# A change to a kernel

A Trainium2 kernel in raw Bass. Each change is traced through the code before it is run; then its result is given, and at the end why.

## The inputs

From the reference program:

~~~python
D_MODEL = 1024
BATCH = 1
SEQ = 256
DEPTH = 2
N_CONV_LAYERS = DEPTH // 2
N_MLA_LAYERS = DEPTH - N_CONV_LAYERS
CONV_WIDTH = 3
V_HEAD_DIM = 128
N_HEADS = D_MODEL // V_HEAD_DIM
QK_NOPE_DIM = 128
QK_ROPE_DIM = 64
KV_LORA_RANK = D_MODEL // 4
Q_LORA_RANK = 3 * D_MODEL // 8
D_FF = -(-8 * D_MODEL // (3 * 256)) * 256
ROPE_THETA = 10000.0
RMS_EPS = 1e-6
Q_BLOCK = 128
DEPTH_2 = 1
EPS = 1e-6
GRID_W = 64
D_MIX = D_MODEL
GLA_HEADS = 4
GLA_DK = 64
GLA_DV = 128
GLA_KEY_WIDTH = GLA_HEADS * GLA_DK
GLA_WIDTH = GLA_HEADS * GLA_DV
GLA_GATE_RANK = 16
GLA_GATE_NORM = 16.0
GLA_CHUNK = 64
ATT_HEADS = 8
ATT_KV_HEADS = 2
ATT_HEAD_DIM = 64
ATT_WIDTH = ATT_HEADS * ATT_HEAD_DIM
ATT_KV_WIDTH = ATT_KV_HEADS * ATT_HEAD_DIM
N_GROUPS = 8
EXPERTS_PER_GROUP = 8
N_EXPERTS = N_GROUPS * EXPERTS_PER_GROUP
TOP_K = 2
D_EXPERT = 512
MOE_BLOCK = 128
D_IN = 2336
_drawn_inputs = setup_inputs
def setup_inputs(seed=0):
    out = dict(first_inputs(seed))
    for name, value in second_inputs(seed + 1).items():
        if name != "x":
            out[name + "_2"] = value
    return out
def setup_inputs(seed=0):
    import zlib
    import numpy as np
    out = dict(_drawn_inputs(seed))
    spreads = {}
    factors = {'conv_ffn_norm_g': 3.571,
     'kv_norm_g': 6.471,
     'kv_latent_norm_g': 5.748,
     'mla_norm_g': 8.0,
     'mla_q_norm_g': 8.0,
     'mla_ffn_norm_g': 3.34,
     'gla_up_fwd_bias_2': 3.766,
     'gla_up_bwd_bias_2': 4.036,
     'gla_out_gain_2': 4.461,
     'q_norm_gain_2': 3.543,
     'k_norm_gain_2': 4.444,
     'att_out_gain_2': 4.831,
     'norm2_gain_2': 2.947,
     'b_group_2': 8.0,
     'b_expert_2': 7.219,
     'final_gain_2': 2.826}
    for name, (base, spread) in spreads.items():
        noise = np.random.default_rng([zlib.crc32(name.encode()), seed]).standard_normal(out[name].shape)
        drawn = base * np.exp(spread * noise) if base else spread * noise
        out[name] = __import__('jax').numpy.asarray(drawn.astype(out[name].dtype))
    for name, factor in factors.items():
        out[name] = (out[name] * factor).astype(out[name].dtype)
    return out
~~~

## The kernel

This version passes the check below. Parts that the changes do not touch are left out, as marked.

~~~python
import concourse.bass as bass
from concourse import mybir
import numpy as np
F32 = mybir.dt.float32
F32R = mybir.dt.float32r
I32 = mybir.dt.int32
U32 = mybir.dt.uint32
ALU = mybir.AluOpType
ACT = mybir.ActivationFunctionType
AX = mybir.AxisListType.X
P = 128
T = 256
TT = T // P
D = 1024
KD = D // P
EPS = 1e-6
DFF = 2816
JC = D // 256
JF = DFF // 256
# ... lines 20 to 32 left out
QUAD = P // CAP
BIG_NEG = -3.0e38
# ... lines 35 to 41 stand in the diff
U_CONV = 0
N_CONV = 4 * JC
U_FFN1 = U_CONV + N_CONV
N_FFN = 3 * JF
U_MLA = U_FFN1 + N_FFN
N_MLA = 14
U_FFN2 = U_MLA + N_MLA
U_WIN = U_FFN2 + N_FFN
N_WIN = 10
U_WOUT = U_WIN + N_WIN
U_MOE = U_WOUT + 4
# ... lines 53 to 55 left out
for _name, _n in (("conv_norm", 8), ("conv_w", 24), ("ffn1_norm", 8), ("kv_norm", 8), ("mla_norm", 8),
                  ("ffn2_norm", 8), ("norm1", 8), ("kv_latent", 2), ("q_norm", 3), ("att_out", 4),
                  ("up_f_bias", 2), ("up_b_bias", 2), ("gla_out", 1), ("final_norm", 8), ("norm2", 8)):
    ROWS[_name] = _at
    _at += _n
NROWS = _at
# ... lines 62 to 68 stand in the diff
NCONST = _at
N_EYE = CONST["iota"][0]
def shape_constants():
    c = np.zeros((P, NCONST), np.float32)
    def put(name, a):
        at, n = CONST[name]
        c[:, at:at + n] = a
    p = np.arange(P)
    put("ident", np.eye(P))
    put("iota", np.arange(64)[None, :] + 0 * p[:, None])
    put("before", p[:, None] < p[None, :])
    put("ones", 1.0)
    tri = np.where(p[None, :] <= p[:, None], 0.0, BIG_NEG)
    put("causal", np.concatenate([tri, np.zeros((P, P)), tri], axis=1))
# ... lines 83 to 89 stand in the diff
        row, col = (t // 64).astype(np.float32), (t % 64).astype(np.float32)
        ang = np.concatenate([row[:, None] * inv, col[:, None] * inv], axis=1).astype(np.float32)
        at = CONST["ax_cos"][0] + 32 * tt
        c[:, at:at + 32] = np.cos(ang)
        at = CONST["ax_sin"][0] + 32 * tt
        c[:, at:at + 32] = np.sin(ang)
    freq = np.float32(10000.0) ** (-np.arange(0, 64, 2, dtype=np.float32) / np.float32(64))
    put("freq", freq[None, :] + 0 * p[:, None])
    put("half", -0.5)
    return c
def program(nc, a, consts_d, out):
    sems, chained = {}, {}
    def s(name):
        name = chained.get(name, name)
        if name not in sems:
            sems[name] = nc.alloc_semaphore(name)
        return sems[name]
    stages = {}
    for kind, runs in (
# ... lines 109 to 122 left out
        base = 0
        for tag, n in runs:
            stages[f"{tag}_{kind}"] = (f"all_{kind}", base)
            base += n
    for sem, runs in (
# ... lines 128 to 130 left out
        base = 0
        for tag, n in runs:
            stages[tag], chained[tag] = (sem, base), sem
            base += n
    def mark(name, n):
        sem, base = stages.get(name, (name, 0))
        return s(sem), base + n
    def sb(name, shape, dt=F32):
# ... lines 139 to 152 stand in the diff
    assert nc.lookup_mloc(wr).addr + 4 * KD * (NG + NE) >= behind + 4 * D
# ... lines 154 to 167 stand in the diff
          for q, name in enumerate(("oT_hi", "oT_lo"))]
    def const(name):
        at, n = CONST[name]
        return cst[:, at:at + n]
    ident = const("ident")
    def col(name, i=0):
        return pcol[:, ROWS[name] + i:ROWS[name] + i + 1]
    def wk(at, n):
        assert at + n <= WORK
        return work[:, at:at + n]
    def bank(b, n=512, at=0):
        return ps[:, b, at:at + n]
    def num(u, i=None):
        return u if i is None else i * RAW + u
    def load(sp, u, unit, i=None):
        src, n = unit
        if u >= RAW:
            sp.wait_ge(s("raw_read"), num(u - RAW + 1, i))
        sp.dma_start(raw[:, u % RAW, 0:n], src).then_inc(s(f"raw_full{u % RAW}"), 16)
    def load_pair(sp, q, unit):
        if q < 2:
# ... lines 189 to 240 stand in the diff
        return pe.matmul(out_ap, stat_lo, mov_hi, start=False, stop=last, skip_group_check=True)
    def keep_busy(pe, n, b):
        for _ in range(n):
            pe.matmul(bank(b), zeros[:, :], zeros[:, None, :].broadcast_to([P, 4, P]), start=True, stop=True, skip_group_check=True)
    def by_channel(pe, u, out_bank, x, i=None, ready=None, halves=False):
        if halves:
            pe.wait_ge(s("first_lo"), 1)
        else:
            unit_ready(pe, u, i)
        hi, lo = weights(u, KD, 256)
        for f in range(2):
            for k in range(KD):
                if halves and f == 0 and k == KD // 2:
                    unit_ready(pe, u, i)
                if ready is not None and f == 0 and k % 2 == 0:
                    pe.wait_ge(*mark(ready, k // 2 + 1))
                last = passes(pe, bank(out_bank, T, f * T), hi[:, k, f * P:(f + 1) * P], lo[:, k, f * P:(f + 1) * P],
                              x[0][:, k, :], x[1][:, k, :], k == 0, k == KD - 1)
        last.then_inc(s("used"), 1)
    def by_token(pe, u, outs, x, chunks, k, c, n, first, last_unit, cols=None, i=None, between=None, ready=None, tiles=range(TT)):
        unit_ready(pe, u, i)
        hi, lo = weights(u, k, c)
        for tt in tiles:
            for part in range(len(outs[tt])):
                for q, ch in enumerate(chunks):
                    if ready is not None and tt == 0 and part == 0 and q % 2 == 0:
                        pe.wait_ge(*mark(ready, ch // 2 + 1))
                    cs = slice(part * n, part * n + n) if cols is None else cols
                    last = passes(pe, outs[tt][part], x[0][:, ch, tt * P:(tt + 1) * P], x[1][:, ch, tt * P:(tt + 1) * P],
                                  hi[:, q, cs], lo[:, q, cs], first and q == 0, last_unit and q == len(chunks) - 1)
                if between is not None and (tt, part) in ((0, 1), (1, 0)):
                    last.then_inc(s("all_acc"), 1)
                    if tt:
                        between()
# ... lines 275 to 280 stand in the diff
            pe.wait_ge(*mark(f"{prev}_h", 3))
        for tt in range(TT):
            for part in range(2):
                pe.matmul(ACC[tt][part][:, 0:P], zeros[:, :], zeros[:, :], start=True, stop=False, skip_group_check=True)
# ... lines 285 to 287 left out
        return a[name][bass.ds(q, 1)].rearrange("a p n -> p (a n)"), a[name].shape[2]
    def conv_unit(kind, j):
# ... lines 290 to 299 stand in the diff
            size[4 * j + q] = UNIT
    for u in range(U_FFN1, U_MLA):
        size[u] = UNIT
    for q, (_, n) in enumerate(mla_units):
        size[U_MLA + q] = n
    for u in range(U_FFN2, U_WIN):
        size[u] = UNIT
    for q, (_, n) in enumerate(win_units):
        size[U_WIN + q] = n
    for q in range(4):
        size[U_WOUT + q] = UNIT
    def ahead_hi(act, u):
        split_hi(act, u + SPLIT, size[u + SPLIT])
    def ahead_lo(dve, u):
        split_lo(dve, u + SPLIT, size[u + SPLIT])
    zeros = sb("zeros", [P, P], F32R)
    sel = sb("sel", [P, TT, P])
# ... lines 317 to 334 left out
        for tt in range(TT):
# ... lines 336 to 339 left out
        pool.tensor_tensor(small[:, 4 + tt:5 + tt], small[:, 2 + tt:3 + tt], const("half")[:, 0:1], ALU.pow).then_inc(s("all_rstd"), 1)
    def norm_pool(pool, tag):
        for tt in range(TT):
# ... lines 343 to 350 left out
        for tt in range(TT):
# ... lines 352 to 354 left out
        for tt in range(TT):
# ... lines 356 to 374 left out
    def add_sums(dve, units_done, prev, split=None):
        for q in range(3):
            if split is not None and q % 2 == 0:
                last = lo_half(dve, split, q // 2)
                if q:
                    last.then_inc(s("raw_read"), 1)
# ... lines 381 to 391 left out
    def both_rstd_pool(pool, tag, at=4):
        pool.wait_ge(*mark(f"{tag}_mean", 1))
        pool.tensor_tensor(small[:, at:at + 2], small[:, 2:4], const("half")[:, 0:1].broadcast_to([P, 2]), ALU.pow).then_inc(s("all_rstd"), 1)
# ... lines 395 to 397 left out
        for tt in range(TT):
# ... lines 399 to 402 left out
        for tt in range(TT):
# ... lines 404 to 410 left out
    def operand_act(act, tag, psum_tag, banks, gain, dst, first=0, at=0, also=None):
        for b, (pb, n) in enumerate(banks):
            act.wait_ge(*mark(psum_tag, at + b + 1))
            if also is not None:
                act.wait_ge(*mark(also, b + 1))
            for q in range(n):
                k = first + 2 * b + q
                last = act.activation(dst[0][:, k, :], bank(pb, T, q * T), ACT.Copy, scale=gain(2 * b + q))
            last.then_inc(s("all_hi"), 1)
    def operand_dve(dve, tag, banks, gain, dst, first=0):
        for b, (pb, n) in enumerate(banks):
            dve.wait_ge(*mark(f"{tag}_hi", b + 1))
            for q in range(n):
                k = first + 2 * b + q
                last = dve.scalar_tensor_tensor(dst[1][:, k, :], bank(pb, T, q * T), gain(2 * b + q),
                                                dst[0][:, k, :].bitcast(F32), ALU.mult, ALU.subtract)
            last.then_inc(s("all_lo"), 1)
    NORM_BANKS = [(0, 2), (1, 2), (2, 2), (3, 2)]
# ... lines 429 to 437 left out
    def parameter_columns(pe, part, b):
# ... lines 439 to 443 left out
        pe.transpose(bank(b, n), work[0:n, ROW_AT + P * part:ROW_AT + P * part + P], ident[0:n, 0:n]).then_inc(s("pcol_T"), 1)
# ... lines 445 to 481 left out
    def conv_act(act):
# ... lines 483 to 488 left out
        for j in range(JC):
            u = conv_first_unit(j)
            def a_hi():
                act.wait_ge(s("cv_y"), 2 * j + 2)
                if j >= 2:
                    act.wait_ge(s("used"), conv_out_unit(j - 2) + 1)
                act.activation(aT_hi[:, j % 2].rearrange("p f t -> p (f t)"), wk(CV + 2048, 512), ACT.Copy)\
                    .then_inc(s("cv_ahi"), 1)
# ... lines 497 to 499 left out
            act.activation(wk(CV, 512), bank(conv_bank(j, 0)), ACT.Copy).then_inc(s("cv_c"), 1)
            ahead_hi(act, u)
            ahead_hi(act, u + 1)
            if j == JC - 1:
                a_hi()
            ahead_hi(act, u + 2)
            if j < JC - 1:
                a_hi()
            if j:
# ... lines 509 to 516 stand in the diff
        dve.tensor_copy(pcol[:, 0:N_FIRST], bank(7, N_FIRST)).then_inc(s("pcol"), 1)
        first_lo(dve)
        dve.wait_ge(s("pcol"), 1)
        operand_dve(dve, "cvx", NORM_BANKS, lambda k: col("conv_norm", k), xT)
        for u in range(1, SPLIT):
            split_lo(dve, u, size[u])
        dve_step(dve, dve.memset(wk(CV + 512, 2 * ZP), 0.0))
        for j in range(JC):
# ... lines 525 to 527 left out
            w = [[col("conv_w", 8 * tap + 2 * j + f) for tap in range(3)] for f in range(2)]
# ... lines 529 to 532 left out
            def a_lo():
                dve.wait_ge(s("cv_ahi"), j + 1)
                dve.tensor_tensor(aT_lo[:, j % 2].rearrange("p f t -> p (f t)"), wk(CV + 2048, 512),
                                  aT_hi[:, j % 2].rearrange("p f t -> p (f t)").bitcast(F32), ALU.subtract)\
                    .then_inc(s("cv_alo"), 1)
# ... lines 538 to 554 left out
            if j == ROWS_AT:
# ... lines 556 to 558 left out
                gain = pcol[:, ROWS["norm1"]:ROWS["norm1"] + KD]
                dve.tensor_tensor(gain, gain, pcol[:, ROWS["final_norm"]:ROWS["final_norm"] + KD], ALU.mult).then_inc(s("norm1_gain"), 1)
            if j == JC - 1:
                a_lo()
            ahead_lo(dve, u + 2)
            if j < JC - 1:
                a_lo()
            if 0 < j < JC - 1:
                ahead_lo(dve, u + 3)
# ... lines 568 to 573 stand in the diff
        other_rows(pe, prev, t)
        def up(u, parity, i=None, ready=None):
            by_channel(pe, u, 2 * parity, xT, i, ready)
            if ready is not None:
                clear_acc(pe, prev)
                rstd_rows_pe(pe, t, RB_BANK)
            by_channel(pe, u + 1, 2 * parity + 1, xT, i)
            if ready is not None:
                pe.wait_ge(s("rb"), rb_turns[t])
        def down(u, slot_j, jj, i=None, last_block=False):
            pe.wait_ge(s(f"{t}_alo"), jj)
            last = by_token(pe, u, ACC, (aT_hi[:, slot_j], aT_lo[:, slot_j]), [0, 1], 2, D, 512, False, last_block, i=i,
                            between=first_rows(pe, t, after) if last_block else None)
            last.then_inc(s("used"), 1)
        up(base, 0, ready=f"{t}x_lo")
        with pe.Fori(0, (JF - 1) // 2) as i:
            for q in range(2):
                up(base + 2 + 3 * q, (1 + q) % 2, i)
                down(base + 4 + 3 * q, q % 2, i * 2 + (1 + q), i)
        down(base + N_FFN - 1, (JF - 1) % 2, JF, last_block=True)
    def ffn_act(act, n, base, prev, gain):
        t = f"ffn{n}"
        squares_act(act, prev, t, 0)
        operand_act(act, f"{t}x", f"{t}_T", NORM_BANKS, gain, xT)
        squares_act(act, prev, t, 1)
        ahead_hi(act, base - 1)
        def gate(jj):
            act.wait_ge(s(f"{t}_g"), jj)
            act.activation(wk(FG, 512), wk(FG + 1024, 512), ACT.Silu).then_inc(s(f"{t}_silu"), 1)
        def a_hi(slot_j, jj, used, i=None):
            act.wait_ge(s(f"{t}_a"), jj)
            if used is not None:
                act.wait_ge(s("used"), num(used, i))
            act.activation(aT_hi[:, slot_j].rearrange("p f t -> p (f t)"), wk(FG + 512, 512), ACT.Copy)\
                .then_inc(s(f"{t}_ahi"), 1)
        ahead_hi(act, base)
# ... lines 610 to 623 stand in the diff
        operand_dve(dve, f"{t}x", NORM_BANKS, gain, xT)
        both_rstd_dve(dve, t)
        rstd_rows_dve(dve, t, 4)
        ahead_lo(dve, base - 1)
# ... lines 628 to 631 left out
        def gate(u, parity, jj0, i=None):
            dve.wait_ge(s("used"), num(u + 1, i))
            if jj0 is not None:
                dve.wait_ge(s(f"{t}_silu"), jj0)
            dve.tensor_tensor(two(wk(FG + 1024, 512)), two(bank(2 * parity)), rb2(2), ALU.mult).then_inc(s(f"{t}_g"), 1)
        def gated(u, parity, jj, jj0, i=None):
            dve.wait_ge(s("used"), num(u + 2, i))
            if jj0 is not None:
                dve.wait_ge(s(f"{t}_ahi"), jj0)
                dve.wait_ge(s(f"{t}_alo"), jj0)
            dve.tensor_tensor(two(wk(FG + 512, 512)), two(bank(2 * parity + 1)), rb2(2), ALU.mult).then_inc(s(f"{t}_u"), 1)
            dve.wait_ge(s(f"{t}_u"), jj)
            dve.wait_ge(s(f"{t}_silu"), jj)
            dve.tensor_tensor(wk(FG + 512, 512), wk(FG + 512, 512), wk(FG, 512), ALU.mult).then_inc(s(f"{t}_a"), 1)
        def a_lo(slot_j, jj):
            dve.wait_ge(s(f"{t}_ahi"), jj)
            dve.tensor_tensor(aT_lo[:, slot_j].rearrange("p f t -> p (f t)"), wk(FG + 512, 512),
                              aT_hi[:, slot_j].rearrange("p f t -> p (f t)").bitcast(F32), ALU.subtract)\
                .then_inc(s(f"{t}_alo"), 1)
        ahead_lo(dve, base)
# ... lines 652 to 666 stand in the diff
                                     small[:, first:first + count], 1.0 / width, EPS, ALU.mult, ALU.add)
        last.then_inc(s("all_mean"), 1)
# ... lines 669 to 678 left out
    CHL = (xT_hi, xT_lo)
# ... lines 680 to 688 left out
        for tt in range(TT):
# ... lines 690 to 716 left out
    def mla_pe(pe):
        u = U_MLA
        other_rows(pe, "ffn1", "mla")
        for q in range(2):
            by_token(pe, u + q, [[bank(4, QR)], [bank(5, QR)]], xS, range(4 * q, 4 * q + 4), 4, QR, QR,
                     q == 0, q == 1, ready="mlaq_lo").then_inc(s("used"), 1)
        def latents(q):
            by_token(pe, u + 2 + q, [[bank(6, 320)], [bank(7, 320)]], xT, range(4 * q, 4 * q + 4), 4, 320, 320,
                     q == 0, q == 1, ready="mlax_lo").then_inc(s("used"), 1)
# ... lines 726 to 820 left out
        for tt in range(TT):
# ... lines 822 to 829 left out
        for half in range(2):
# ... lines 831 to 853 left out
    def mla_act(act):
# ... lines 855 to 875 left out
        def queries_read(done, first, heads, b):
            act.wait_ge(*done)
            act.activation(wk(QN + T * first, T * heads), ps[:, b:b + heads // 2, :].rearrange("p b n -> p (b n)"), ACT.Copy).then_inc(s("qn_read"), 1)
        def keys_read(q, b):
            act.wait_ge(s("keys"), q + 1)
            act.activation(wk(KN + 1024 * q, 1024), ps[:, b:b + 2, :].rearrange("p b n -> p (b n)"), ACT.Copy).then_inc(s("kn_read"), 1)
        def rotated_read(half):
            act.wait_ge(s("qpe_T"), half + 1)
            act.activation(wk(QPT + 512 * half, 512), bank(half), ACT.Copy).then_inc(s("qpt"), 1)
        def head(t):
# ... lines 886 to 894 left out
            if 1 <= t <= HEADS:
# ... lines 896 to 899 left out
                act.activation(wk(PT + 384 * (v % 2), 384), bank(2, 384), ACT.Copy).then_inc(s("pt_read"), 1)
            if t >= 2:
                v = t - 2
                act.wait_ge(s("att"), v + 1)
                act.activation(xT_hi[:, v, :], bank(3, T, T * (v % 2)), ACT.Copy).then_inc(s("at_hi"), 1)
# ... lines 905 to 908 left out
        act.activation(wk(KPT, T), bank(3, T), ACT.Copy).then_inc(s("kpt"), 1)
# ... lines 910 to 912 left out
        for half in range(2):
# ... lines 914 to 931 left out
    def mla_dve(dve):
# ... lines 933 to 941 left out
        for tt in range(TT):
# ... lines 943 to 950 left out
        for tt in range(TT):
# ... lines 952 to 956 left out
        for tt in range(TT):
# ... lines 958 to 966 left out
        def values_read(unit, q):
            dve.wait_ge(s("used"), unit + 1)
# ... lines 969 to 1019 left out
        ahead_lo(dve, u + 11)
    GROW = 9216
# ... lines 1022 to 1028 stand in the diff
        for tt in range(TT):
            dve.tensor_tensor(h[:, tt, :], h[:, tt, :], wk(GROW, D), ALU.mult).then_inc(s("gained"), 1)
# ... lines 1031 to 1035 left out
        for tt in range(TT):
            dve.tensor_scalar(h[:, tt, :], h[:, tt, :], small[:, 4 + tt:5 + tt], None, ALU.mult).then_inc(s("normed_h"), 1)
        dve.wait_ge(*mark("n1_rstd", 1))
        dve_step(dve, dve.tensor_tensor(small[:, SCALES:SCALES + 2], small[:, 24:26], small[:, 4:6], ALU.mult))
        rstd_rows_dve(dve, "n1", SCALES)
# ... lines 1041 to 1047 stand in the diff
            act.activation(wk(D * tt, D), h[:, tt, :], ACT.Square, accum_out=small[:, 6 + tt:7 + tt]).then_inc(s("all_ssq"), 1)
    def end1_pool(pool):
        both_rstd_pool(pool, "end1")
        pool.wait_ge(*mark("n1_mean", 1))
        pool.tensor_tensor(small[:, 24:26], small[:, 22:24], const("half")[:, 0:1].broadcast_to([P, 2]), ALU.pow).then_inc(s("all_rstd"), 1)
    GQ, GK, GV, SG, ZT, QK, AV = 2048, 2560, 3072, 4096, 5120, 5632, 6912
# ... lines 1054 to 1062 left out
    REF = (CH // 2 - 1, CH // 2)
    LAST = (CH - 1, 0)
# ... lines 1065 to 1075 stand in the diff
        unit_ready(pe, u + 3)
        hi, lo = weights(u + 3, KD, 160)
# ... lines 1078 to 1093 stand in the diff
        halves(8, 4, 0)
        pe.wait_ge(s("qk"), 1)
# ... lines 1096 to 1101 left out
        for tt in range(TT):
# ... lines 1103 to 1130 left out
        for odd in (1, 0):
# ... lines 1132 to 1146 left out
        for tt in range(TT):
# ... lines 1148 to 1167 left out
        for tt in range(TT):
# ... lines 1169 to 1175 left out
    def win_act(act):
# ... lines 1177 to 1181 left out
        for tt in range(TT):
# ... lines 1183 to 1202 left out
        for tt in range(TT):
# ... lines 1204 to 1209 left out
        act.activation(wk(KT, T), bank(2, T), ACT.Copy).then_inc(s("akt"), 1)
# ... lines 1211 to 1217 left out
        for tt in range(TT):
# ... lines 1219 to 1225 left out
        for at, first, n in parts:
# ... lines 1227 to 1229 left out
        for at, first, n in parts:
# ... lines 1231 to 1237 left out
    def rope_tabs_pool(pool):
        pool.wait_ge(s("rowp"), 16 * 4)
        for kind in range(2):
            even, odd = (rowp[:, 64 * kind:64 * kind + 64].rearrange("p (c e) -> p c e", e=2)[:, :, e] for e in range(2))
# ... lines 1242 to 1256 left out
        for tt in range(TT):
# ... lines 1258 to 1262 left out
        for tt in range(TT):
# ... lines 1264 to 1346 left out
    def gla_states_dve(dve):
# ... lines 1348 to 1351 left out
        for q in range(3):
            for d in range(2):
                n = q + 1 if d == 0 else 2 - q
                m = n - 1 if d == 0 else n + 1
                for r in range(2):
# ... lines 1357 to 1359 left out
                    else:
                        prev = wk(A[(5, 8)[d]] + 256 * (m - 1 if d == 0 else m) + DV * r, DV)
                        at = A[2] + 512 * d + T * r + CH * m + LAST[d]
                        last = dve.scalar_tensor_tensor(dst, prev, work[:, at:at + 1], added(d, m, r), ALU.mult, ALU.add)
# ... lines 1364 to 1366 left out
    def gla_sum_dve(dve):
        dve.wait_ge(*mark("past_read", 1))
        dve.wait_ge(*mark("own", 1))
        for tt in range(TT):
            for par in range(2):
                o = lambda v: v.rearrange("p (r q c) -> p r q c", q=2, c=DV)[:, :, par, :]
# ... lines 1373 to 1381 stand in the diff
    def gqa_pe(pe):
        def scores(t):
            c, par = slot(t)
            rows = slice(64 * par, 64 * par + 64)
            for tt in range(TT):
                last = pe.matmul(bank(t % 2, T, T * tt), xw(QT, 1024)[rows, T * c + P * tt:T * c + P * tt + P],
                                 work[rows, KT:KT + T], start=True, stop=True, skip_group_check=True)
            last.then_inc(s("ascores"), 1)
        def turned(v):
            if v:
                pe.wait_ge(s("apt_read"), v)
            for kk in range(TT):
                for tt in range(TT):
                    last = pe.transpose(bank(P_BANK, P, T * kk + P * tt), xw(PB2 + 512 * (v % 2) + T * tt + P * kk, P), ident)
# ... lines 1396 to 1461 left out
        for tt in range(TT):
# ... lines 1463 to 1465 left out
    def gqa_act(act):
        for t in range(AH + 1):
# ... lines 1468 to 1477 left out
            if t == 4:
                act.wait_ge(*mark("past", 1))
                act.activation(blk(0), ps[:, 6:8, :].rearrange("p b n -> p (b n)"), ACT.Copy).then_inc(s("past_read"), 1)
            if t >= 1:
# ... lines 1482 to 1485 left out
                act.activation(xw(PT2 + 512 * (v % 2), 512), bank(P_BANK), ACT.Copy).then_inc(s("apt_read"), 1)
            if t >= 7:
                pair_hi(act, t - 6)
            if t == 1:
                act.wait_ge(*mark("kl_T", 1))
                act.activation(blk(6), ps[:, 4:6, :].rearrange("p b n -> p (b n)"), ACT.Copy).then_inc(s("klt"), 1)
# ... lines 1492 to 1500 left out
        for tt in range(TT):
# ... lines 1502 to 1504 left out
    def gqa_dve(dve):
# ... lines 1506 to 1519 left out
        def gated(tt):
            dve.wait_ge(*mark("g_rstd", tt + 1))
            for q in range(4 * tt, 4 * tt + 4):
                last = dve.scalar_tensor_tensor(wk(OG + P * q, P), wk(OSUM + P * q, P), small[:, 80 + q:81 + q],
                                                wk(SG + P * q, P), ALU.mult, ALU.mult)
            last.then_inc(s("og"), 1)
# ... lines 1526 to 1549 left out
        for tt in range(TT):
# ... lines 1551 to 1571 left out
        for half, b in enumerate((3, 1)):
# ... lines 1573 to 1622 left out
        for tt in range(TT):
# ... lines 1624 to 1627 left out
        for tt in range(TT):
# ... lines 1629 to 1631 left out
    def router_dve(dve):
        def add_part(q):
# ... lines 1634 to 1636 left out
            else:
                dve.wait_ge(s("used"), U_MOE)
# ... lines 1639 to 1683 left out
        def gates(tt):
# ... lines 1685 to 1687 left out
            dve.tensor_tensor(at(30), at(17), at(16), ALU.subtract).then_inc(s("vdiff"), 1)
# ... lines 1689 to 1703 left out
    def by_tile(at, n=1):
# ... lines 1705 to 1713 left out
        for tt in range(TT):
            last = dve.tensor_scalar(wk(GATE + NE * tt, NE), wk(ONE + 128 * tt, NE), by_tile(36)[:, tt, :], None, ALU.mult)
        dve_step(dve, last)
        for tt in range(TT):
# ... lines 1718 to 1756 left out
    def expert_loop(eng, r, step):
        with eng.Fori(0, LOOPS) as i:
# ... lines 1759 to 1763 left out
    def slot_of(d):
        if place(d) == KEPT:
            return kept_slot[:, :, :]
# ... lines 1767 to 1779 stand in the diff
        return at.rearrange("p (s c) -> p s c", s=2)
    def landed(d):
# ... lines 1782 to 1791 left out
    def moe_sp(sp):
        def first_free(k):
            if k == 0:
                sp.wait_ge(s("raw_read"), U_WOUT)
            elif k == 2:
                sp.wait_ge(*mark("osum", 2))
            elif k in (3, 7):
                sp.wait_ge(s("used"), U_WOUT)
            elif k == 4:
                sp.wait_ge(*mark("on_T", 2))
            else:
                sp.wait_ge(s("used"), U_WOUT + 1 + (1, 5, 8, 6).index(k) if k < 9 else U_MOE)
# ... lines 1804 to 1820 left out
        def one_round(r):
# ... lines 1822 to 1845 left out
            for half, sem in ((0, landed(DOUBLES - 1)), (1, s("moe_last"))):
                sp.dma_start(slot_of(DOUBLES - 1)[:, half, :], a["moe_units"][DOUBLES - 1, :, UNIT * half:UNIT * half + UNIT]).then_inc(sem, 16)
# ... lines 1848 to 1967 left out
    def moe_act(act):
# ... lines 1969 to 1975 left out
        def gu_out(at, d, par):
            act.wait_ge(s("moe_read"), doubles_before(at, d + 2))
            act.activation(wk(GU, BLK), bank(par, BLK), ACT.Copy).then_inc(s("gu_read"), 1)
# ... lines 1979 to 1983 left out
        def y_out(at, d, par, b):
            act.wait_ge(s("moe_read"), doubles_before(at, d + 1))
            act.activation(wk(YS + BLK * par, BLK), bank(b, BLK), ACT.Copy).then_inc(s("y_out"), 1)
# ... lines 1987 to 2012 left out
        def last_out(done):
            act.wait_ge(s("moe_read"), done * DOUBLES)
            act.activation(wk(YS + BLK, BLK), bank(0, BLK), ACT.Copy).then_inc(s("y_out"), 1)
# ... lines 2016 to 2024 left out
        def column(at, e, tt, n=1):
# ... lines 2026 to 2088 left out
    def end_act(act, n):
        act.wait_ge(s("combined"), n + 1)
        for tt in range(TT):
            for part in range(2):
                if (tt, part) != (0, 0):
                    act.wait_ge(s("gained_out"), 1 if tt == 0 else 2)
                act.activation(part_of(wk(SQ[0] + D * tt, D), part), part_sums(tt, part), ACT.Square, scale=1.0 / 32,
                               accum_out=small[:, 2 * part + tt:2 * part + tt + 1]).then_inc(s("all_ssq"), 1)
        act.wait_ge(*mark("end_rstd", TT))
        act.activation(h[:, 1, HALF:D], h[:, 1, HALF:D], ACT.Copy, scale=small[:, 7:8]).then_inc(s("result_act"), 1)
# ... lines 2099 to 2101 left out
        for tt in range(TT):
            pool.wait_ge(*mark("end_mean", tt + 1))
            pool.tensor_tensor(small[:, 6 + tt:7 + tt], small[:, 4 + tt:5 + tt], const("half")[:, 0:1], ALU.pow).then_inc(s("all_rstd"), 1)
    def end_dve(dve, n):
        def gained(part):
            dve.tensor_tensor(part_of(h[:, 1, :], part), part_sums(1, part), part_of(frow[:, :], part), ALU.mult).then_inc(s("gained_out"), 1)
# ... lines 2108 to 2136 left out
    with nc.Block() as block:
        def load_rows(eng, names):
            for name, src in names:
# ... lines 2140 to 2144 left out
                eng.dma_start(work[row:row + v.shape[0], at:at + P], v).then_inc(s("first_params" if first else "params"), 16)
        @block.sync
        def _(sp):
# ... lines 2148 to 2150 left out
            sp.dma_start(raw[:, 0, 0:half], first[:, 0:half]).then_inc(s("first_half"), 16)
            sp.dma_start(raw[:, 0, half:UNIT], first[:, half:UNIT]).then_inc(s("raw_full0"), 16)
# ... lines 2153 to 2212 left out
                pool.tensor_tensor(small[:, N2 + tt:N2 + tt + 1], small[:, N2_MEAN + tt:N2_MEAN + tt + 1], const("half")[:, 0:1], ALU.pow)\
# ... lines 2214 to 2312 left out
~~~

## The check

Each version is built for the chip and then run in the instruction-level simulator with its race detector on. The run must end, and the outputs must be finite and agree with the reference within bounds. A version can fail by a data race, a semaphore race, a deadlock, NaN or inf, wrong values, a read of memory that it has not written, or a refusal by the build. The simulator fills memory that was never written with NaN and refuses most reads of bytes that still belong to an earlier tile.

## Change 1, to the kernel above

~~~diff
--- before.py
+++ after.py
@@ -35,7 +35,8 @@
 UNIT = 2048
 RAW = 6
 SPLIT = 3
-RING = RAW + 2 * SPLIT
+LINE = 16
+SPLIT_W = 2 * UNIT + LINE
 SCRATCH = 2048
 KEPT_AT = SCRATCH + 128
 RING_AT = KEPT_AT + 2 * UNIT * 4
@@ -62,7 +63,7 @@
 CONST = {}
 _at = 0
 for _name, _n in (("ident", 128), ("half", 2), ("iota", 64), ("before", 128), ("ones", 128), ("causal", 384),
-                  ("keep_f", 64), ("keep_b", 64), ("fold", 64), ("ax_cos", 64), ("ax_sin", 64),
+                  ("keep_f", 64), ("keep_b", 64), ("ax_cos", 64), ("ax_sin", 64),
                   ("freq", 32)):
     CONST[_name] = (_at, _n)
     _at += _n
@@ -83,7 +84,6 @@
     s, q = p[:, None] % 64, np.arange(64)[None, :]
     put("keep_f", s <= q)
     put("keep_b", s >= q)
-    put("fold", s == q)
     inv = np.float32(10000.0) ** (-np.arange(0, 32, 2, dtype=np.float32) / np.float32(32))
     for tt in range(TT):
         t = tt * P + p
@@ -139,14 +139,28 @@
         return nc.alloc_sbuf_tensor(name, shape, dt)
     kept_slot = sb("kept_slot", [P, 2, UNIT])
     assert nc.lookup_mloc(kept_slot).addr == KEPT_AT
-    ring = sb("ring", [P, RAW + 2 * SPLIT, UNIT])
-    raw = ring[:, 0:RAW, :]
-    w_split = nc.alloc_sbuf_tensor_at("w_split", [P, SPLIT, 2, UNIT], F32R, offset=RING_AT + RAW * UNIT * 4)
-    assert nc.lookup_mloc(ring).addr == RING_AT
-    w_pair = nc.alloc_sbuf_tensor_at("w_pair", [P, RING, UNIT], F32R, offset=RING_AT)
-    def pair_at(q):
-        return ((U_MOE + 2) % RAW, (U_MOE + 4) % RAW, RAW + 2 * (U_WOUT % SPLIT), RAW + 2 * ((U_WOUT + 1) % SPLIT))[q]
-    x_slots = sb("x_slots", [P, 4, UNIT])
+    raw = sb("raw", [P, RAW, UNIT])
+    split = sb("split", [P, SPLIT * SPLIT_W])
+    split_base = nc.lookup_mloc(split).addr
+    assert nc.lookup_mloc(raw).addr == RING_AT and split_base == RING_AT + 4 * RAW * UNIT
+    w_split = nc.alloc_sbuf_tensor_at("w_split", [P, SPLIT * SPLIT_W], F32R, offset=split_base)
+    w_raw = nc.alloc_sbuf_tensor_at("w_raw", [P, RAW, UNIT], F32R, offset=RING_AT)
+    def slot_start(v, odd):
+        line = (split_base + 4 * v * SPLIT_W) // 64 % 2
+        return v * SPLIT_W + LINE * (line != odd)
+    def part(u, half, at, n):
+        at += slot_start(u % SPLIT, still[u]) + UNIT * half
+        return w_split[:, at:at + n]
+    def whole_slot(v):
+        at = slot_start(v, 0)
+        return split[:, at:at + 2 * UNIT].rearrange("p (u n) -> p u n", u=2)
+    def pair_part(q, half):
+        if q < 2:
+            k = (U_MOE + 2 * (q + 1)) % RAW + half
+            return w_raw[:, k, :], raw[:, k, :]
+        v = (U_WOUT + q - 2) % SPLIT
+        at = slot_start(v, 0) + UNIT * half
+        return w_split[:, at:at + UNIT], split[:, at:at + UNIT]
     cst = sb("cst", [P, NCONST])
     wr = sb("wr", [P, KD, NG + NE])
     behind = -(-(nc.lookup_mloc(cst).addr + 4 * CONST["causal"][0]) // 32) * 32
@@ -154,14 +168,17 @@
     late_consts = nc.alloc_sbuf_tensor_at("late_consts", [P, D], F32, offset=behind)
     pcol = sb("pcol", [P, NROWS])
     h = sb("h", [P, TT, D])
-    at = nc.lookup_mloc(x_slots).addr
-    xT_hi, xT_lo, xS_hi, xS_lo = (nc.alloc_sbuf_tensor_at(name, [P, KD, T], F32R, offset=at + 4 * UNIT * q)
-                                  for q, name in enumerate(("xT_hi", "xT_lo", "xS_hi", "xS_lo")))
-    aT_hi = xS_hi[:, 0:4, :].rearrange("p (s f) t -> p s f t", s=2)
-    aT_lo = xS_lo[:, 0:4, :].rearrange("p (s f) t -> p s f t", s=2)
     small = sb("small", [P, 256])
     WORK = 14336
     work = sb("work", [P, WORK])
+    x_slots = sb("x_slots", [P, 4 * UNIT + LINE])
+    x_at = nc.lookup_mloc(x_slots).addr
+    xS_hi, xS_lo, xT_hi, xT_lo = (nc.alloc_sbuf_tensor_at(name, [P, KD, T], F32R, offset=x_at + 4 * UNIT * q)
+                                  for q, name in enumerate(("xS_hi", "xS_lo", "xT_hi", "xT_lo")))
+    xU_hi, xU_lo = (nc.alloc_sbuf_tensor_at(name, [P, KD, T], F32R, offset=x_at + 4 * (UNIT * q + LINE)) for q, name in ((2, "xU_hi"), (3, "xU_lo")))
+    assert x_at % 128 == 0 and nc.lookup_mloc(work).addr % 128 == 0
+    aT_hi = xS_hi[:, 0:4, :].rearrange("p (s f) t -> p s f t", s=2)
+    aT_lo = xS_lo[:, 0:4, :].rearrange("p (s f) t -> p s f t", s=2)
     ps = nc.alloc_psum_tensor("ps", [P, 8, 512], F32)
     OUT_AT = WORK - 2 * KD * T
     oT = [nc.alloc_sbuf_tensor_at(name, [P, KD, T], F32R, offset=nc.lookup_mloc(work).addr + 4 * (OUT_AT + KD * T * q))
@@ -189,52 +206,49 @@
             sp.wait_ge(s("raw_read"), U_WIN + (6, 8)[q])
         else:
             sp.wait_ge(s("used"), U_WIN + 6 + q)
-        sp.dma_start(ring[:, pair_at(q) + 1, :], unit[0]).then_inc(s(f"raw_full{(U_WOUT + q) % RAW}"), 16)
+        sp.dma_start(pair_part(q, 1)[1], unit[0]).then_inc(s(f"raw_full{(U_WOUT + q) % RAW}"), 16)
     def pair_hi(act, q):
         u = U_WOUT + q
         act.wait_ge(s(f"raw_full{u % RAW}"), 16 * (u // RAW + 1))
-        act.activation(w_pair[:, pair_at(q), :], ring[:, pair_at(q) + 1, :], ACT.Copy).then_inc(s("hi_done"), 1)
+        act.activation(pair_part(q, 0)[0], pair_part(q, 1)[1], ACT.Copy).then_inc(s("hi_done"), 1)
     def pair_lo(dve, q):
         dve.wait_ge(s("hi_done"), U_WOUT + q + 1)
-        dve.tensor_tensor(w_pair[:, pair_at(q) + 1, :], ring[:, pair_at(q) + 1, :], w_pair[:, pair_at(q), :].bitcast(F32), ALU.subtract)\
+        dve.tensor_tensor(pair_part(q, 1)[0], pair_part(q, 1)[1], pair_part(q, 0)[0].bitcast(F32), ALU.subtract)\
             .then_inc(s("raw_read"), 1)
     def split_hi(act, u, n, i=None):
         rev = u // RAW + 1
         act.wait_ge(s(f"raw_full{u % RAW}"), 16 * rev if i is None else i * 16 + 16 * rev)
         if u >= SPLIT:
             act.wait_ge(s("used"), num(u - SPLIT + 1, i))
-        act.activation(w_split[:, u % SPLIT, 0, 0:n], raw[:, u % RAW, 0:n], ACT.Copy).then_inc(s("hi_done"), 1)
+        act.activation(part(u, 0, 0, n), raw[:, u % RAW, 0:n], ACT.Copy).then_inc(s("hi_done"), 1)
     def split_lo(dve, u, n, i=None):
         dve.wait_ge(s("hi_done"), num(u + 1, i))
-        dve.tensor_tensor(w_split[:, u % SPLIT, 1, 0:n], raw[:, u % RAW, 0:n],
-                          w_split[:, u % SPLIT, 0, 0:n].bitcast(F32), ALU.subtract).then_inc(s("raw_read"), 1)
+        dve.tensor_tensor(part(u, 1, 0, n), raw[:, u % RAW, 0:n], part(u, 0, 0, n).bitcast(F32), ALU.subtract).then_inc(s("raw_read"), 1)
     def lo_half(dve, u, half):
         n = size[u] // 2
-        at = slice(n * half, n * half + n)
+        at = n * half
         dve.wait_ge(s("hi_done"), u + 1)
-        return dve.tensor_tensor(w_split[:, u % SPLIT, 1, at], raw[:, u % RAW, at], w_split[:, u % SPLIT, 0, at].bitcast(F32), ALU.subtract)
+        return dve.tensor_tensor(part(u, 1, at, n), raw[:, u % RAW, at:at + n], part(u, 0, at, n).bitcast(F32), ALU.subtract)
     def first_hi(act):
         half = UNIT // 2
         act.wait_ge(s("first_half"), 16)
-        act.activation(w_split[:, 0, 0, 0:half], raw[:, 0, 0:half], ACT.Copy).then_inc(s("first_hi"), 1)
+        act.activation(part(0, 0, 0, half), raw[:, 0, 0:half], ACT.Copy).then_inc(s("first_hi"), 1)
         act.wait_ge(s("raw_full0"), 16)
-        act.activation(w_split[:, 0, 0, half:UNIT], raw[:, 0, half:UNIT], ACT.Copy).then_inc(s("hi_done"), 1)
+        act.activation(part(0, 0, half, half), raw[:, 0, half:UNIT], ACT.Copy).then_inc(s("hi_done"), 1)
     def first_lo(dve):
         half = UNIT // 2
         dve.wait_ge(s("first_hi"), 1)
-        dve.tensor_tensor(w_split[:, 0, 1, 0:half], raw[:, 0, 0:half], w_split[:, 0, 0, 0:half].bitcast(F32), ALU.subtract)\
+        dve.tensor_tensor(part(0, 1, 0, half), raw[:, 0, 0:half], part(0, 0, 0, half).bitcast(F32), ALU.subtract)\
             .then_inc(s("first_lo"), 1)
         dve.wait_ge(s("hi_done"), 1)
-        dve.tensor_tensor(w_split[:, 0, 1, half:UNIT], raw[:, 0, half:UNIT], w_split[:, 0, 0, half:UNIT].bitcast(F32), ALU.subtract)\
+        dve.tensor_tensor(part(0, 1, half, half), raw[:, 0, half:UNIT], part(0, 0, half, half).bitcast(F32), ALU.subtract)\
             .then_inc(s("raw_read"), 1)
     def unit_ready(pe, u, i=None):
         pe.wait_ge(s("raw_read"), num(u + 1, i))
     def weights(u, k, c):
         if u >= U_WOUT:
-            return tuple(w_pair[:, pair_at(u - U_WOUT) + half, 0:k * c].rearrange("p (k c) -> p k c", k=k) for half in range(2))
-        v = u % SPLIT
-        return (w_split[:, v, 0, 0:k * c].rearrange("p (k c) -> p k c", k=k),
-                w_split[:, v, 1, 0:k * c].rearrange("p (k c) -> p k c", k=k))
+            return tuple(pair_part(u - U_WOUT, half)[0].rearrange("p (k c) -> p k c", k=k) for half in range(2))
+        return tuple(part(u, half, 0, k * c).rearrange("p (k c) -> p k c", k=k) for half in range(2))
     def passes(pe, out_ap, stat_hi, stat_lo, mov_hi, mov_lo, first, last):
         pe.matmul(out_ap, stat_hi, mov_hi, start=first, stop=False, skip_group_check=True)
         pe.matmul(out_ap, stat_hi, mov_lo, start=False, stop=False, skip_group_check=True)
@@ -275,6 +289,7 @@
         return last
     xT = (xT_hi, xT_lo)
     xS = (xS_hi, xS_lo)
+    xU = (xU_hi, xU_lo)
     ACC = [[bank(4), bank(5)], [bank(6), bank(7)]]
     def clear_acc(pe, prev=None):
         if prev is not None:
@@ -290,10 +305,19 @@
         return packed("conv_units", 4 * j + kind)
     def ffn_unit(n, kind, j):
         return packed(f"ffn{n}_units", j * 3 + kind)
+    def conv_out_unit(j):
+        return U_CONV + (4 * j + 6 if j < JC - 1 else N_CONV - 1)
     mla_units = [packed(name, q) for name, qs in (("dq_units", range(2)), ("dkv_units", range(2)), ("uq_first_units", [0]), ("uq_rope_units", [0]),
                                                   ("ukv_units", [0]), ("uq_last_units", range(2)), ("ukv_units", [1]), ("wo_units", range(4))) for q in qs]
     win_units = [packed("win_units", q) for q in range(3)] + [packed("win_gate_units", 0)] + [packed("win_units", q) for q in range(3, 9)]
     wout_units = [packed("wout_units", q) for q in range(4)]
+    still = [0] * U_MOE
+    for u in range(U_CONV, U_MLA):
+        still[u] = 1
+    for u in range(U_FFN2, U_WIN):
+        still[u] = 1
+    for q in (4, 5, 7, 8, 10, 11, 12, 13):
+        still[U_MLA + q] = 1
     size = [0] * U_MOE
     for j in range(JC):
         for q in range(4):
@@ -509,8 +533,6 @@
                 ahead_hi(act, u + 3)
             if j == ROWS_AT:
                 rope_tables_act(act)
-    def conv_out_unit(j):
-        return U_CONV + (4 * j + 6 if j < JC - 1 else N_CONV - 1)
     def conv_dve(dve):
         norm_dve(dve, "cv")
         dve.wait_ge(s("pcol_T"), 1)
@@ -568,6 +590,7 @@
             if j == ROWS_AT:
                 rope_tables_dve(dve)
     FG = 4096
+    FFN_LOOPS = (JF - 3) // 2
     def ffn_pe(pe, n, base):
         t = f"ffn{n}"
         prev, after = (("cv", "mla"), ("mla", "n1"))[n - 1]
@@ -610,14 +633,17 @@
         ahead_hi(act, base + 1)
         gate(1)
         a_hi(0, 1, None)
-        with act.Fori(0, (JF - 1) // 2) as i:
+        def block(q, u, jj, i=None):
+            split_hi(act, u + SPLIT, size[u + SPLIT], i)
+            gate(jj)
+            a_hi((1 + q) % 2, jj, u, i)
+            split_hi(act, u + SPLIT + 1, size[u + SPLIT + 1], i)
+            split_hi(act, u + SPLIT + 2, size[u + SPLIT + 2], i)
+        with act.Fori(0, FFN_LOOPS) as i:
             for q in range(2):
-                u = base + 2 + 3 * q
-                split_hi(act, u + SPLIT, UNIT, i)
-                gate(i * 2 + (2 + q))
-                a_hi((1 + q) % 2, i * 2 + (2 + q), u, i)
-                split_hi(act, u + SPLIT + 1, UNIT, i)
-                split_hi(act, u + SPLIT + 2, size[u + SPLIT + 2], i)
+                block(q, base + 2 + 3 * q, i * 2 + (2 + q), i)
+        for q in range(2):
+            block(q, base + 2 + 3 * q + FFN_LOOPS * RAW, 2 * FFN_LOOPS + 2 + q)
     def ffn_dve(dve, n, base, gain, prev):
         t = f"ffn{n}"
         add_sums(dve, base, prev, base + 1)
@@ -652,15 +678,18 @@
         gate(base, 0, None)
         gated(base, 0, 1, None)
         a_lo(0, 1)
-        with dve.Fori(0, (JF - 1) // 2) as i:
+        def block(q, u, jj, i=None):
+            split_lo(dve, u + SPLIT - 1, size[u + SPLIT - 1], i)
+            gate(u, (1 + q) % 2, jj, i)
+            split_lo(dve, u + SPLIT, size[u + SPLIT], i)
+            gated(u, (1 + q) % 2, jj + 1, jj, i)
+            a_lo((1 + q) % 2, jj + 1)
+            split_lo(dve, u + SPLIT + 1, size[u + SPLIT + 1], i)
+        with dve.Fori(0, FFN_LOOPS) as i:
             for q in range(2):
-                u = base + 2 + 3 * q
-                split_lo(dve, u + SPLIT - 1, UNIT, i)
-                gate(u, (1 + q) % 2, i * 2 + (1 + q), i)
-                split_lo(dve, u + SPLIT, UNIT, i)
-                gated(u, (1 + q) % 2, i * 2 + (2 + q), i * 2 + (1 + q), i)
-                a_lo((1 + q) % 2, i * 2 + (2 + q))
-                split_lo(dve, u + SPLIT + 1, UNIT, i)
+                block(q, base + 2 + 3 * q, i * 2 + (1 + q), i)
+        for q in range(2):
+            block(q, base + 2 + 3 * q + FFN_LOOPS * RAW, 2 * FFN_LOOPS + 1 + q)
     def rstd_dve(dve, tag, groups, at, n):
         for first, count, width in groups:
             last = dve.tensor_scalar(small[:, at + first - groups[0][0]:at + first - groups[0][0] + count],
@@ -1022,7 +1051,7 @@
     SCALES = 26
     def end1_dve(dve):
         add_sums(dve, U_WIN, "ffn2", U_WIN + 1)
-        operand_dve(dve, "n1x", NORM_BANKS, lambda k: col("norm1", k), xT)
+        operand_dve(dve, "n1x", NORM_BANKS, lambda k: col("norm1", k), xU)
         dve.wait_ge(s("grow"), 16)
         dve.wait_ge(*mark("end1_ssq", 2))
         dve.tensor_scalar(small[:, 2:4], small[:, 0:2], 1.0 / D, EPS, ALU.mult, ALU.add).then_inc(s("all_mean"), 1)
@@ -1041,7 +1070,7 @@
     def end1_act(act):
         squares_act(act, "ffn2", "end1", 0)
         act.wait_ge(s("norm1_gain"), 1)
-        operand_act(act, "n1x", "n1_T", NORM_BANKS, lambda k: col("norm1", k), xT)
+        operand_act(act, "n1x", "n1_T", NORM_BANKS, lambda k: col("norm1", k), xU)
         squares_act(act, "ffn2", "end1", 1)
         for tt in range(TT):
             act.wait_ge(s("gained"), tt + 1)
@@ -1065,11 +1094,11 @@
     def win_pe(pe):
         u = U_WIN
         other_rows(pe, "ffn2", "n1")
-        by_token(pe, u, [[bank(7, 256, 256 * tt)] for tt in range(TT)], xT, range(KD), KD, 256, 256, True, True, ready="n1x_lo")\
+        by_token(pe, u, [[bank(7, 256, 256 * tt)] for tt in range(TT)], xU, range(KD), KD, 256, 256, True, True, ready="n1x_lo")\
             .then_inc(s("used"), 1)
         def halves(unit, b, q):
             outs = [[bank(b + tt, 256, 256 * q)] for tt in range(TT)]
-            by_token(pe, u + unit, outs, xT, range(KD), KD, 256, 256, True, True).then_inc(s("used"), 1)
+            by_token(pe, u + unit, outs, xU, range(KD), KD, 256, 256, True, True).then_inc(s("used"), 1)
         halves(1, 4, 0)
         rstd_rows_pe(pe, "n1", 0)
         halves(2, 4, 1)
@@ -1078,16 +1107,16 @@
         for z in range(2):
             for k in range(KD):
                 last = passes(pe, bank(6, T, T * z), hi[:, k, 16 * z:16 * z + P], lo[:, k, 16 * z:16 * z + P],
-                              xT_hi[:, k, :], xT_lo[:, k, :], k == 0, k == KD - 1)
+                              xU_hi[:, k, :], xU_lo[:, k, :], k == 0, k == KD - 1)
         last.then_inc(s("used"), 1)
-        by_channel(pe, u + 4, 2, xT)
+        by_channel(pe, u + 4, 2, xU)
         pe.wait_ge(*mark("zt", 1))
         for d in range(2):
             for r in range(2):
                 last = pe.matmul(bank(d, T, T * r), up[0:16, d, P * r:P * r + P], work[0:16, ZT + T * d:ZT + T * d + T],
                                  start=True, stop=True, skip_group_check=True)
         last.then_inc(s("logits"), 1)
-        by_channel(pe, u + 5, 3, xT)
+        by_channel(pe, u + 5, 3, xU)
         pe.wait_ge(*mark("qk_read", 1))
         halves(6, 6, 0)
         halves(7, 6, 1)
@@ -1373,9 +1402,9 @@
                 last = dve.tensor_tensor(o(wk(OSUM + 512 * tt, 512)), o(bank(4 + tt)),
                                          wk(A[0] + 512 * par + 256 * tt, 256).rearrange("p (r c) -> p r c", c=DV), ALU.add)
             last.then_inc(s("osum"), 1)
-    QT, KT, PB2, PT2, OA, ON = 4096, ZT, 5120, 6144, 7168, 4096
+    QT, KT, PB2, PT2, OA, ON = 0, ZT, 1024, 2048, 3072, 0
     def xw(at, n):
-        return x_slots[:, :, :].rearrange("p s n -> p (s n)")[:, at:at + n]
+        return x_slots[:, at:at + n]
     def slot(hd):
         return hd % 4, hd // 4
     P_BANK, O_BANK, OG_BANK, ON_BANK = 2, 3, 4, 0
@@ -1767,13 +1796,13 @@
         k = place(d) - (place(d) > KEPT)
         if k in (0, 1, 5):
             at = (U_MOE + 2 * (0, 1, 5).index(k)) % RAW
-            return ring[:, at:at + 2, :]
+            return raw[:, at:at + 2, :]
         if k in (2, 9):
             return wk(0 if k == 2 else OUT_AT, 2 * UNIT).rearrange("p (u n) -> p u n", u=2)
         if k in (3, 4):
-            return x_slots[:, 2:4, :] if k == 4 else x_slots[:, 0:2, :]
-        at = RAW + 2 * ((U_WOUT + 1 + k - 6) % SPLIT)
-        return ring[:, at:at + 2, :]
+            at = 0 if k == 4 else 2 * UNIT
+            return x_slots[:, at:at + 2 * UNIT].rearrange("p (u n) -> p u n", u=2)
+        return whole_slot((U_WOUT + 1 + k - 6) % SPLIT)
     APART_LOADS = 3
     def apart_chunk(k):
         at = (wk(XT2, D), wk(XT2 + D, D), frow[:, :], late_consts[:, :])[k]
~~~

### Trace

**Step 1. The diff, hunk by hunk.**
- Constants: `RING` goes; `LINE = 16` and `SPLIT_W = 4112` come in.
- `fold` leaves `CONST` and `shape_constants`.
- `ring` becomes `raw` plus a flat `split`. New helpers are `slot_start`, `part`, `whole_slot` and `pair_part`.
- `x_slots` moves behind `work`, is flat with 16 spare floats, and holds xS first, then xT. `xU_hi` and `xU_lo` are xT shifted by 16 floats.
- The pair, split and weight helpers use the new addresses.
- `xU` is defined, `conv_out_unit` moves up, and `still[]` is added.
- FFN ACT and DVE loops: 5 trips become 4 plus a peeled block pair.
- `end1_*` and `win_pe` use xU instead of xT.
- `QT, PB2, PT2, OA, ON` drop by 4096, and `slot_of` is adapted.

**Step 2. Addresses and space.** KEPT_AT is 2048+128 = 2176, and RING_AT is 2176+16384 = 18560. `raw` takes 49152 and ends at 67712, which is the asserted `split_base`. `split` takes 3·4112·4 = 49344 and ends at 117056. `cst` has 1122 columns, 4488 bytes, ending at 121544, or 121568 at 32-byte rounding (assumed from the code's own rounding of `behind`). `wr` takes 2304, to 123872. `pcol` with 102 rows takes 408, rounded to 124288. `h` ends at 132480, `small` at 133504, `work` at 190848 and `x_slots` (32832 bytes) at 223680.

The old order gives 116864, 149632, 154400, 156704, 157120, then 8192+1024+57344, again 223680. Growth of 192+64 bytes is paid by the 256 bytes of `fold`, so later allocations stay where they were.

The alignment assertion wants multiples of 128: 133504 = 1043·128 and 190848 = 1491·128. Both hold. The `behind` assertion: 117056+1800 rounds to 118880, plus 4096 is 122976, below 123872.

**Step 3. Is `fold` still read?** No printed line calls `const("fold")`. Many lines are left out, so this cannot be fully closed; a surviving call would be a build error.

**Step 4. Slot shifts.** `4 * SPLIT_W` is 16448 = 257·64, and split_base/64 = 1058, so the parities of slots 0, 1, 2 are 0, 1, 0. With `odd`=1 the starts are 16, 4112, 8240; with `odd`=0 they are 0, 4128, 8224. The worst span is 16+4096 = 4112, exactly a slot, so neighbours are never touched.

**Step 5. Can a shifted unit overwrite a live one?** Unit u's hi may now cover 16 floats of unit u-3's lo. ACT waits `used` at `num(u - SPLIT + 1)`, so the PE has completed u-3. The PE had itself waited on `raw_read` for that unit, which covers both DVE accesses. DVE's lo write waits `hi_done` for u, hence comes after the same point.

**Step 6. Is `still` constant over looped units?** `part` uses `still[u]` of trip 0. U_FFN1=16, U_MLA=49, U_FFN2=63, U_WIN=96, U_WOUT=106 and U_MOE=110. ACT trip 0 handles base+5 to base+10, and trip 3 reaches base+28, inside the 33 units, all `still` 1. Peeled u = base+26 and base+29 split base+29..31 and base+32..34, each with its own static `still`.

DVE trip 0 handles base+4 to base+9, and trip 3 reaches base+27. The peeled blocks do base+28..30 and base+31..33. Unit base+34 is left for the next stage; `add_sums(..., U_WIN, "ffn2", U_WIN + 1)` shows that for FFN2. For FFN1 the matching MLA lines are left out, but the old loop ended at the same unit.

The PE keeps five trips, yet its weights run from base+2 to base+31 and then base+32, all `still` 1. The slot is preserved because a trip advances 6 units, a multiple of 3.

**Step 7. Peeled counts.** ACT `jj` is 8+2+q = 10, 11, what i=4 gave. DVE `jj` is 9, 10, with `jj + 1` 10, 11, again the old values. For u = base+26, `num(u, None)` equals 4·6+base+2. In `split_hi`, `rev` grows by 4, replacing `i * 16` at i=4. `used` waits agree likewise.

**Step 8. Changed sizes.** Unit 49 was split with UNIT and now with `size[49]`. `mla_pe` reads 4·QR; `bank(4, QR)` and three q_norm rows make QR 384, so 1536 elements. The load and `size` both come from the packed unit's width, so readers stay covered. Units 96 and 97 are read as 8·256 = 2048.

**Step 9. Pairs.** q=0 sits in raw 4,5 (112%6), q=1 in raw 0,1 (114%6), matching the old indices. q=2 uses slot 1 and q=3 slot 2, parity start 0, as WIN units do with `still` 0. `load_pair` for q=2 waits `used` ≥ 104, so unit 103 (slot 1) is finished; q=3 waits 105, unit 104 (slot 2). The full 2048 elements rearrange with k·c = 2048 for two chunks of 1024; the WOUT call is not printed.

**Step 10. xU against xT.** xU_hi spans 4112 to 6160, xU_lo 6160 to 8208, the exact end of `x_slots`. xU_hi's tail touches xT_lo's first 16 floats. ACT writes xU only after `n1_T`, whose PE transposes follow FFN2's up matmuls. The Trainium skill (TensorE) says matmuls start and complete in program order, so all xT readers are done. DVE writes xU_lo after the matching `_hi` mark. No FFN2 ACT or DVE access to xT remains, since their operands were waited on through `ffn2x_lo`. Every printed `win_pe` reader is switched: `by_token`, `halves`, the gate unit and both `by_channel` calls. An unswitched one in the hidden tail cannot be excluded.

**Step 11. Attention scratch and MoE slots.** QT 0..1024, PB2 1024..2048, PT2 2048..3072 and OA 3072..4096 fill xS exactly as before, relative to its start. `slot_of` k=3 is 4096..8192 and waits `used` ≥ U_WOUT, after xU's last reader, unit 105. k=4 is 0..4096 and waits `on_T`. The split slots: k=6 gives slot 2 and waits `used` 110 (pair 3); k=7 slot 0 waits 106 (unit 105); k=8 slot 1 waits 109 (pair 2). All order the overwrite. k=0, 1, 5 index raw 2, 4, 0, as before.

**Step 12. Names and legality.** `part` is also a loop variable, but only local to functions such as `by_token`, which reaches the helper through `weights`. `split` as an `add_sums` parameter shadows locally, and `lo_half` sees the tensor-independent `part`. `pair_part` returns F32R for writes and F32 for reads, as before. Operands keep all 128 partitions from partition 0 and stay 4-byte aligned, which the Trainium skill's SBUF page requires.

**Step 13. Weighing.** No printed line yields a fault. The riskiest new access is ACT's hi write of a unit whose shift differs from the slot's former owner; `act.wait_ge(s("used"), num(u - SPLIT + 1, i))` closes it. Remaining risk is hidden uses of `ring`, `fold` or xT. The forecast is a pass.

Verdict before the run: it passes the check (chance of passing: 88 in 100).

### Result

The version passed the check. It also gave the right result on a Trainium2 chip.

## Why change 1 passed

A near version read memory that it had not written, or went out of bounds:

~~~text
RuntimeError: Attempt to read data for sbuf tensor w_split_49 (id: 9) accessed memory that's partially uninitialized
~~~

From that version to this one:

~~~diff
--- before.py
+++ after.py
@@ -591,4 +591,5 @@
                 rope_tables_dve(dve)
     FG = 4096
+    FFN_LOOPS = (JF - 3) // 2
     def ffn_pe(pe, n, base):
         t = f"ffn{n}"
@@ -633,12 +634,15 @@
         gate(1)
         a_hi(0, 1, None)
-        with act.Fori(0, (JF - 1) // 2) as i:
+        def block(q, u, jj, i=None):
+            split_hi(act, u + SPLIT, size[u + SPLIT], i)
+            gate(jj)
+            a_hi((1 + q) % 2, jj, u, i)
+            split_hi(act, u + SPLIT + 1, size[u + SPLIT + 1], i)
+            split_hi(act, u + SPLIT + 2, size[u + SPLIT + 2], i)
+        with act.Fori(0, FFN_LOOPS) as i:
             for q in range(2):
-                u = base + 2 + 3 * q
-                split_hi(act, u + SPLIT, UNIT, i)
-                gate(i * 2 + (2 + q))
-                a_hi((1 + q) % 2, i * 2 + (2 + q), u, i)
-                split_hi(act, u + SPLIT + 1, UNIT, i)
-                split_hi(act, u + SPLIT + 2, size[u + SPLIT + 2], i)
+                block(q, base + 2 + 3 * q, i * 2 + (2 + q), i)
+        for q in range(2):
+            block(q, base + 2 + 3 * q + FFN_LOOPS * RAW, 2 * FFN_LOOPS + 2 + q)
     def ffn_dve(dve, n, base, gain, prev):
         t = f"ffn{n}"
@@ -675,13 +679,16 @@
         gated(base, 0, 1, None)
         a_lo(0, 1)
-        with dve.Fori(0, (JF - 1) // 2) as i:
+        def block(q, u, jj, i=None):
+            split_lo(dve, u + SPLIT - 1, size[u + SPLIT - 1], i)
+            gate(u, (1 + q) % 2, jj, i)
+            split_lo(dve, u + SPLIT, size[u + SPLIT], i)
+            gated(u, (1 + q) % 2, jj + 1, jj, i)
+            a_lo((1 + q) % 2, jj + 1)
+            split_lo(dve, u + SPLIT + 1, size[u + SPLIT + 1], i)
+        with dve.Fori(0, FFN_LOOPS) as i:
             for q in range(2):
-                u = base + 2 + 3 * q
-                split_lo(dve, u + SPLIT - 1, UNIT, i)
-                gate(u, (1 + q) % 2, i * 2 + (1 + q), i)
-                split_lo(dve, u + SPLIT, UNIT, i)
-                gated(u, (1 + q) % 2, i * 2 + (2 + q), i * 2 + (1 + q), i)
-                a_lo((1 + q) % 2, i * 2 + (2 + q))
-                split_lo(dve, u + SPLIT + 1, UNIT, i)
+                block(q, base + 2 + 3 * q, i * 2 + (1 + q), i)
+        for q in range(2):
+            block(q, base + 2 + 3 * q + FFN_LOOPS * RAW, 2 * FFN_LOOPS + 1 + q)
     def rstd_dve(dve, tag, groups, at, n):
         for first, count, width in groups:
~~~

The fragile place is the end of the FFN loops. `part` picks the address with `slot_start(u % SPLIT, still[u])` while the program is built, so every trip of a `Fori` keeps trip 0's placement.

With five trips, the last trip's ACT blocks also split base+33 and base+34. These are units 49 and 50 after FFN1 and 96 and 97 after FFN2. Their `still` is 0, but the loop body takes `still[base+9]` and `still[base+10]`, both 1. Their readers after the loop call `part` with the unit's own value.

Unit 50 is in slot 2. The loop writes its hi half from 8240, and later readers start at 8224. Conv and FFN1 units have `still` 1, so floats 8224 to 8239 had never been written. That fits "partially uninitialized" on `w_split`. The reader is likely DVE's lo split of unit 50, though the message names no instruction. Unit 49 would be written from 4112 and read from 4128: written bytes, 16 floats off.

`FFN_LOOPS = (JF - 3) // 2` stops ACT at base+28 and DVE at base+27. The peeled calls then look up `still[u]` and `size[u]` for each real unit. The deciding rule, one build-time address per loop body, comes from the code; the message confirms its effect.

The trace in hindsight. The forecast was right. Step 6 decided it: it asked whether `still` is constant over looped units, bounded ACT at base+28 and DVE at base+27, and gave the peeled units their static values. It did not spell out that a fifth trip would place units 49 and 50 with `still` 1. Step 12 is loose in two details: the DMA in `load_pair` writes through the F32 view `pair_part(q, 1)[1]` and the PE reads the F32R view through `weights`, so the views do not split into writes and reads, and the `xw(QT, 1024)[rows, ...]` operands use 64 partitions, not 128. Both are unchanged in kind from the old version. Steps 3, 9, 10 and 11 lean partly on left-out lines: a use of `fold`, the WOUT call, other readers of xT, and the extents and readers of the attention scratch. The pass settles that no executed left-out line needs `fold` or `ring`, and that no stale xT reader spoils the result. The chip run gave the right result too.

To carry over. When a buffer's address comes from a per-unit table read at build time, check that every unit reached by each loop trip, including look-ahead into the next stage, has the table value of trip 0.
